# A change to a kernel

A Trainium2 kernel in Tile. Each change is traced through the code before it is run; then its result is given, and at the end why.

## The inputs

From the reference program:

~~~python
D_MODEL = 1024
BATCH = 1
SEQ = 512
DEPTH = 2
CHUNK = 64
N_META = 16
D_MIX = D_MODEL
D_POOL = D_MIX // 4
D_CONV = D_MIX // 4
D_RET = D_MIX - D_POOL - D_CONV
POOL_WINDOWS = (2, 4, 8, 16)
N_POOL_GROUPS = len(POOL_WINDOWS)
POOL_GROUP = D_POOL // N_POOL_GROUPS
CONV_WIDTH = 31
RET_HEADS = 4
RET_HEAD_DIM = D_RET // RET_HEADS
ROPE_BASE = 10000.0
D_FF = ((8 * D_MODEL // 3 + 63) // 64) * 64
D_IN = D_POOL + 2 * D_CONV + 4 * D_RET
DEEPNORM_ALPHA = (2.0 * DEPTH) ** 0.25
DEEPNORM_BETA = (8.0 * DEPTH) ** -0.25
LN_EPS = 1e-5
kernel_name = "hybrid_pool_conv_retention_deepnorm_trunk"
_drawn_inputs = setup_inputs
def setup_inputs(seed: int = 0) -> dict:
    key = jax.random.key(seed)
    ks = jax.random.split(key, 24)
    nrm = lambda k, shape, s: jax.random.normal(k, shape, jnp.float32) * s
    ones_n = lambda k, shape: 1.0 + 0.05 * jax.random.normal(k, shape, jnp.float32)
    return {
        "x": nrm(ks[0], (BATCH, SEQ, D_MODEL), 1.0),
        "meta": nrm(ks[1], (N_META, D_MODEL), 1.0),
        "ln_in_g": ones_n(ks[2], (D_MODEL,)),
        "ln_in_b": nrm(ks[3], (D_MODEL,), 0.02),
        "ffn1_w13": nrm(ks[4], (DEPTH, D_MODEL, 2 * D_FF), D_MODEL ** -0.5),
        "ffn1_w2": nrm(ks[5], (DEPTH, D_FF, D_MODEL), DEEPNORM_BETA * D_FF ** -0.5),
        "w_in": nrm(ks[6], (DEPTH, D_MODEL, D_IN), D_MODEL ** -0.5),
        "pool_w": nrm(ks[7], (DEPTH, N_POOL_GROUPS, POOL_GROUP, POOL_GROUP), POOL_GROUP ** -0.5),
        "pool_scale": ones_n(ks[8], (DEPTH, D_POOL)),
        "conv_dw": nrm(ks[9], (DEPTH, CONV_WIDTH, D_CONV), CONV_WIDTH ** -0.5),
        "conv_db": nrm(ks[10], (DEPTH, D_CONV), 0.02),
        "conv_ln_g": ones_n(ks[11], (DEPTH, D_CONV)),
        "conv_ln_b": nrm(ks[12], (DEPTH, D_CONV), 0.02),
        "conv_pw": nrm(ks[13], (DEPTH, D_CONV, D_CONV), D_CONV ** -0.5),
        "ret_gn_g": ones_n(ks[14], (DEPTH, D_RET)),
        "w_out": nrm(ks[15], (DEPTH, D_MIX, D_MODEL), DEEPNORM_BETA * D_MIX ** -0.5),
        "ffn2_w13": nrm(ks[16], (DEPTH, D_MODEL, 2 * D_FF), D_MODEL ** -0.5),
        "ffn2_w2": nrm(ks[17], (DEPTH, D_FF, D_MODEL), DEEPNORM_BETA * D_FF ** -0.5),
        "ln_g": ones_n(ks[18], (DEPTH, 3, D_MODEL)),
        "ln_b": nrm(ks[19], (DEPTH, 3, D_MODEL), 0.02),
    }
def setup_inputs(seed=0):
    import zlib
    import numpy as np
    out = dict(_drawn_inputs(seed))
    spreads = {}
    factors = {'ln_in_b': 2.774,
     'pool_scale': 5.417,
     'conv_db': 8.0,
     'conv_ln_g': 6.151,
     'conv_ln_b': 22.35,
     'ret_gn_g': 5.453}
    for name, (base, spread) in spreads.items():
        noise = np.random.default_rng([zlib.crc32(name.encode()), seed]).standard_normal(out[name].shape)
        drawn = base * np.exp(spread * noise) if base else spread * noise
        out[name] = __import__('jax').numpy.asarray(drawn.astype(out[name].dtype))
    for name, factor in factors.items():
        out[name] = (out[name] * factor).astype(out[name].dtype)
    return out
~~~

## The kernel

This version passes the check below. Parts that the changes do not touch are left out, as marked.

~~~python
from contextlib import ExitStack, nullcontext
import numpy as np
import concourse.bass as bass
import concourse.tile as tile
from concourse import mybir
from concourse.masks import make_identity
F32 = mybir.dt.float32
F32R = mybir.dt.float32r
I32 = mybir.dt.int32
AF = mybir.ActivationFunctionType
ALU = mybir.AluOpType
PSUM = bass.MemoryType.PSUM
P = 128
D = 1024
KT = D // P
SEQ = 512
NM = 16
DEPTH = 2
CHUNK = 64
FF = 2752
NU = 21
TAPS = 31
HEADS = 4
WINDOWS = (2, 4, 8, 16)
ALPHA = (2.0 * DEPTH) ** 0.25
EPS = 1e-5
GUESS = -1.8352576891032042e-20
TILES = {"x": 32, "h": 16, "hc": 32, "g": 4, "r2": 2, "sm": 5, "s": 2, "q": 4, "dg": 2}
BANKS = {"acc": 4, "att": 2, "stat": 2}
RAW, WB = 3, 7
SKEW, AHEAD = 6, 3
PACE = (4, 3, 3, 2, 0)
ON_POOL = ("f0a_0", "f0a_1", "f0a_21")
LATE, LATE_W, LATE_B = 3, 2, 2
CA, CB = 256, 272
NT = 272
L = SEQ + NM
V_LNIN = 0
V_LN = 16
V_LAY = V_LN + DEPTH * 3 * 16
V_PER = 2 + 2 + 2 + 2 + 4 + 2 * TAPS
NV = V_LAY + DEPTH * V_PER
PARTS = ([0, 1, 21, 2, 3, 4], list(range(5, 13)), list(range(13, 21)))
def trunk(ctx, tc, a):
    nc = tc.nc
    const = ctx.enter_context(tc.tile_pool(name="const", bufs=1))
    wp = ctx.enter_context(tc.tile_pool(name="wp", bufs=6))
    tp = ctx.enter_context(tc.tile_pool(name="tp", bufs=1))
    sq_pool = ctx.enter_context(tc.tile_pool(name="seqp", bufs=1))
    pp = ctx.enter_context(tc.tile_pool(name="pp", bufs=1, space=PSUM))
    def t(name, tag, dt=F32):
        return tp.tile([P, NT], dt, tag=tag, name=name, bufs=TILES[tag])
    def acc(name, tag="acc"):
        return pp.tile([P, 512], F32, tag=tag, name=name, bufs=BANKS[tag])
    def stat(name):
        return acc(name, "stat")
    def raw(r):
        return r.bitcast(F32)
    vec = const.tile([P, NV], F32, name="vec")
    def col(j, lo=0, hi=P):
        return vec[lo:hi, j : j + 1]
    def weights(src, n, name, e=nc.vector):
        w = wp.tile([P, 1024], F32, tag="raw", name=f"{name}_r", bufs=RAW)
        hi = wp.tile([P, 1024], F32R, tag="hi", name=f"{name}_h", bufs=WB)
        lo = wp.tile([P, 1024], F32R, tag="lo", name=f"{name}_l", bufs=WB)
        nc.sync.dma_start(out=w[:, :n], in_=src)
        nc.scalar.copy(out=hi[:, :n], in_=w[:, :n])
        for c in range(0, n, 512):
            sl = slice(c, min(c + 512, n))
            e.tensor_tensor(out=lo[:, sl], in0=w[:, sl], in1=raw(hi[:, sl]), op=ALU.subtract)
        return hi, lo
    def split(src, n, name, tag="hc"):
        hi, lo = t(f"{name}_h", tag, F32R), t(f"{name}_l", tag, F32R)
        nc.scalar.copy(out=hi[:, :n], in_=src)
        nc.vector.tensor_tensor(out=lo[:, :n], in0=src, in1=raw(hi[:, :n]), op=ALU.subtract)
        return hi, lo
    def mm3(out, w, x, start, stop):
        (wh, wl), (xh, xl) = w, x
        nc.tensor.matmul(out, lhsT=wh, rhs=xh, start=start, stop=False)
        nc.tensor.matmul(out, lhsT=wh, rhs=xl, start=False, stop=False)
        nc.tensor.matmul(out, lhsT=wl, rhs=xh, start=False, stop=stop)
    def at(pair, sl):
        return pair[0][:, sl], pair[1][:, sl]
    ident = const.tile([P, P], F32, name="ident")
    make_identity(nc, ident)
    ident_r = const.tile([P, P], F32R, name="ident_r")
    nc.scalar.copy(out=ident_r, in_=ident)
    ones = {}
    for n in (D, 256, P, 1):
        ones[n] = const.tile([P, 1 if n == P else P], F32, name=f"ones{n}")
        nc.vector.memset(ones[n], 1.0 / n)
    h = [[None, None] for _ in range(KT)]
    xs = [[None, None] for _ in range(KT)]
    bits = const.tile([P, 2], I32, name="bits")
    nc.vector.memset(bits[:, 0:1], 1)
    nc.vector.memset(bits[:, 1:2], -1)
    def inv_root(var, p, k, name):
        v, y, w, g = (sq_pool.tile([P, 4], F32, tag=f"nw{i}", name=f"{name}_{i}", bufs=3) for i in "vywg")
# ... lines 99 to 105 left out
        for i in range(3):
            nc.vector.scalar_tensor_tensor(out=w, in0=g, scalar=-0.5 * GUESS, in1=y, op0=ALU.mult, op1=ALU.mult)
            nc.vector.scalar_tensor_tensor(out=y, in0=w, scalar=1.5, in1=y, op0=ALU.add, op1=ALU.mult)
            if i < 2:
                nc.vector.scalar_tensor_tensor(out=g, in0=w, scalar=1.5, in1=g, op0=ALU.add, op1=ALU.mult)
        return y
    def inv_root_by_row(var, p, k, name):
        y = inv_root(var, p, k, name)
        nc.vector.tensor_scalar(out=y, in0=y, scalar1=GUESS, scalar2=None, op0=ALU.mult)
        return y
    rooted = {}
    def inv_var(squares, n, width, name):
        k = {256: 2, 264: 3, 272: 4}[n]
        b = n // k
        rs = stat(f"{name}_rs")
        var = rs[:, NT : NT + 4]
        for j in range(k):
            nc.tensor.matmul(var[:b, j : j + 1], lhsT=squares[:, j * b : (j + 1) * b], rhs=ones[width][:, 0:1], start=True, stop=True)
        y = inv_root(var[:b, :k], b, k, name)
        diag = t(f"{name}_dg", "dg")
        rooted["last"] = nc.vector.scalar_tensor_tensor(
            out=diag[:b, :n].rearrange("p (k b) -> p k b", k=k), in0=ident[:b, :b].unsqueeze(1).to_broadcast([b, k, b]), scalar=GUESS,
            in1=y.unsqueeze(2).to_broadcast([b, k, b]), op0=ALU.mult, op1=ALU.mult,
        ).ins
        return rs, diag[:b, :n]
    def inv_spread(made, n, name):
        rs, diag = made
        nc.tensor.matmul(rs[:, :n], lhsT=ones[1][: diag.shape[0], :], rhs=diag, start=True, stop=True)
        return rs[:, :n]
    def moments(mv, parts, name):
        st = sq_pool.tile([P, 4, 6], F32, tag="bn", name=f"{name}_st", bufs=4)
        n = mv.shape[0]
        for j, y in enumerate(parts):
            nc.vector.bn_stats(out=st[:n, j, :], in_=y)
        return nc.vector.bn_aggr(out=mv, in_=st[:n, : len(parts)]).ins
    tok = []
    for tt in range(5):
        y = wp.tile([P, 1024], F32, tag="hi" if tt < 3 else "lo", name=f"xtok{tt}", bufs=WB)
        tok.append(y[: NM if tt == 4 else P])
    def load_tokens(tts):
        for tt in tts:
            for c in range(0, D, 512):
                sl = slice(c, c + 512)
                nc.sync.dma_start(out=tok[tt][:, sl], in_=a["meta"][:, sl] if tt == 4 else a["x"][tt * P : (tt + 1) * P, sl])
    rows = [[], []]
    entered = {}
    def enter(s):
        group = ((0, 1), (2, 3, 4))[s]
        k = len(group)
        mv = sq_pool.tile([P, 3, 2], F32, tag="mv2", name=f"in{s}_mv", bufs=2)
        if s:
            nc.gpsimd.memset(mv[:, 2, :], 0.0)
        with tc.issue_after(entered["last"]) if s else nullcontext():
            for i, tt in enumerate(group):
                moments(mv[: tok[tt].shape[0], i, :], [tok[tt][:, :512], tok[tt][:, 512:]], f"in{tt}")
        rs = inv_root_by_row(mv[:, :k, 1], P, k, f"in{s}")
        nb = sq_pool.tile([P, 3], F32, tag="nb", name=f"in{s}_nb", bufs=2)[:, :k]
        last = nc.vector.scalar_tensor_tensor(out=nb, in0=mv[:, :k, 0], scalar=-1.0, in1=rs, op0=ALU.mult, op1=ALU.mult)
        for c in range(0, D, 512):
            for i, tt in enumerate(group):
                p, y = tok[tt].shape[0], tok[tt][:, c : c + 512]
                if i == 0:
                    last = nc.vector.tensor_scalar(out=y, in0=y, scalar1=mv[:p, i, 0:1], scalar2=rs[:p, i : i + 1], op0=ALU.subtract, op1=ALU.mult)
                else:
                    nc.scalar.activation(y, y, AF.Identity, scale=rs[:p, i : i + 1], bias=nb[:p, i : i + 1])
        entered["last"] = last.ins
        rows[s] = [(tok[tt], tok[tt].shape[0]) for tt in group]
    def turn(s):
        n = (CA, CB)[s]
        for m in range(KT):
            ps = acc(f"tr{s}_{m}", "stat" if m % 2 else "att")
            c0 = 0
            for y, p in rows[s]:
                nc.tensor.transpose(out=ps[:, c0 : c0 + p], in_=y[:, m * P : (m + 1) * P], identity=ident[:p, :p])
                c0 += p
            x0 = t(f"x0_{m}_{s}", "h")
            hi, lo = t(f"x0_{m}_{s}_h", "x", F32R), t(f"x0_{m}_{s}_l", "x", F32R)
            g_, b_ = col(V_LNIN + m), col(V_LNIN + 8 + m)
            if m % 2:
                nc.scalar.activation(x0[:, :n], ps[:, :n], AF.Identity, scale=g_, bias=b_)
            else:
                nc.vector.tensor_scalar(out=x0[:, :n], in0=ps[:, :n], scalar1=g_, scalar2=b_, op0=ALU.mult, op1=ALU.add)
            nc.scalar.copy(out=hi[:, :n], in_=x0[:, :n])
            e = nc.gpsimd if m % 2 else nc.vector
            e.tensor_tensor(out=lo[:, :n], in0=x0[:, :n], in1=raw(hi[:, :n]), op=ALU.subtract)
            xs[m][s] = (hi, lo)
    def center(tiles, n, width, name):
        s = tiles[0]
        if len(tiles) > 1:
            s = t(f"{name}_s", "s")
            nc.gpsimd.tensor_tensor(out=s[:, :n], in0=tiles[0][:, :n], in1=tiles[1][:, :n], op=ALU.add)
            for i, y in enumerate(tiles[2:]):
                e = nc.vector if i == len(tiles) - 3 else nc.gpsimd
                e.tensor_tensor(out=s[:, :n], in0=s[:, :n], in1=y[:, :n], op=ALU.add)
        mean = stat(f"{name}_mean")
        nc.tensor.matmul(mean[:, :n], lhsT=ones[width], rhs=s[:, :n], start=True, stop=True)
        k = len(tiles)
        early = k // 2 if k > 2 else 0
        ss, q = [], []
        for i, y in enumerate(tiles):
            nc.vector.tensor_tensor(out=y[:, :n], in0=y[:, :n], in1=mean[:, :n], op=ALU.subtract)
            q.append(t(f"{name}_q{i}", "q"))
            nc.scalar.activation(q[i][:, :n], y[:, :n], AF.Square)
            if i == early or i == 0:
                ss.append(q[i])
            else:
                e = nc.gpsimd if i < early else nc.vector
                e.tensor_tensor(out=ss[-1][:, :n], in0=ss[-1][:, :n], in1=q[i][:, :n], op=ALU.add)
        if early:
            nc.vector.tensor_tensor(out=ss[0][:, :n], in0=ss[0][:, :n], in1=ss[1][:, :n], op=ALU.add)
        return inv_spread(inv_var(ss[0], n, width, name), n, name)
    def norm_stats(s, n, name):
        return center([h[m][s] for m in range(KT)], n, D, name)
    def norm_apply(s, n, rs, v, ms, name):
        for m in ms:
            y = h[m][s]
            nc.vector.scalar_tensor_tensor(out=y[:, :n], in0=y[:, :n], scalar=col(v + m), in1=rs, op0=ALU.mult, op1=ALU.mult)
            hi, lo = t(f"{name}_x{m}h", "x", F32R), t(f"{name}_x{m}l", "x", F32R)
            if m % 2:
                nc.scalar.activation(y[:, :n], y[:, :n], AF.Identity, bias=col(v + 8 + m))
                nc.scalar.copy(out=hi[:, :n], in_=y[:, :n])
                nc.gpsimd.tensor_tensor(out=lo[:, :n], in0=y[:, :n], in1=raw(hi[:, :n]), op=ALU.subtract)
            else:
                nc.scalar.activation(hi[:, :n], y[:, :n], AF.Identity, bias=col(v + 8 + m))
                nc.vector.scalar_tensor_tensor(out=lo[:, :n], in0=y[:, :n], scalar=col(v + 8 + m), in1=raw(hi[:, :n]), op0=ALU.add, op1=ALU.subtract)
            xs[m][s] = (hi, lo)
    def residual(m, s, n, ps, first):
        if first:
            h[m][s] = t(f"h{m}_{s}", "h")
            y = h[m][s][:, :n]
            xh, xl = xs[m][s]
            nc.vector.scalar_tensor_tensor(out=y, in0=raw(xh[:, :n]), scalar=ALPHA, in1=ps, op0=ALU.mult, op1=ALU.add)
            nc.vector.scalar_tensor_tensor(out=y, in0=raw(xl[:, :n]), scalar=ALPHA, in1=y, op0=ALU.mult, op1=ALU.add)
        else:
            y = h[m][s][:, :n]
            nc.vector.tensor_tensor(out=y, in0=y, in1=ps, op=ALU.add)
    def normed(n, step, ns, v, name):
        for s in range(2):
            for m in range(n - SKEW):
                step(m, s)
        for m in range(n - SKEW, n):
            step(m, 0)
        ra = norm_stats(0, ns[0], f"{name}0")
        first = rooted["first"] = rooted["last"]
        norm_apply(0, ns[0], ra, v, range(4), f"{name}0")
        for m in range(n - SKEW, n):
            with tc.issue_after(first) if m >= n - LATE else nullcontext():
                step(m, 1)
        rb = norm_stats(1, ns[1], f"{name}1")
        rooted["second"] = rooted["last"]
        norm_apply(0, ns[0], ra, v, range(4, KT), f"{name}0")
        norm_apply(1, ns[1], rb, v, range(KT), f"{name}1")
    def in_two(jobs, first, between={}):
        for s in range(2):
            for i, j in enumerate(jobs[:first]):
                if (i, s) in between:
                    between[i, s]()
                yield j, s
        for j in jobs[first:]:
            yield j, 0
            yield j, 1
    def project(ws, s, n, name):
        ps = [acc(f"{name}_{i}") for i in range(len(ws))]
        for k in range(KT):
            for w, p_ in zip(ws, ps):
                mm3(p_[:, :n], at(w, slice(k * P, (k + 1) * P)), at(xs[k][s], slice(0, n)), k == 0, k == KT - 1)
        return ps
    def unit_weights(u, src, name):
        e = nc.gpsimd if name in ON_POOL else nc.vector
        if u == 21:
            return [weights(src["q"], 1024, f"{name}w", e)]
        return [weights(src["p"][u, 0], 1024, f"{name}a"), weights(src["p"][u, 1], 1024, f"{name}u", e)]
    def hidden(u, w, s, n, name):
        ps = project(w, s, n, f"{name}p{s}")
# ... lines 280 to 292 left out
        return split(g[:, :n], n, f"{name}x{s}")
    def hidden_part(part, src, ns, name, between={}):
        hid, w = {}, {}
        for u, s in in_two(PARTS[part], AHEAD if part == 0 else 0, between):
            if s == 0:
                i = PARTS[part].index(u)
                late = part == 0 and "first" in rooted and i >= LATE_W
                with tc.issue_after(rooted["second" if i >= LATE_B else "first"]) if late else nullcontext():
                    w[u] = unit_weights(u, src, f"{name}_{u}")
                hid[u] = []
            hid[u].append(hidden(u, w[u], s, ns[s], f"{name}_{u}"))
        return hid
    def stacked(src, n, name):
        w = wp.tile([P, 1024], F32, tag="raw", name=f"{name}_r", bufs=RAW)
        tmp = wp.tile([P, 1024], F32R, tag="lo", name=f"{name}_t", bufs=WB)
        st = wp.tile([P, 1024], F32R, tag="hi", name=f"{name}_s", bufs=WB)
        nc.sync.dma_start(out=w[:64, :n], in_=src)
        entered["ffn"] = nc.sync.dma_start(out=w[64:, :n], in_=src).ins
        nc.scalar.copy(out=tmp[64:, :n], in_=w[64:, :n])
        nc.scalar.copy(out=st[:64, :n], in_=w[:64, :n])
        nc.vector.tensor_tensor(out=st[64:, :n], in0=w[64:, :n], in1=raw(tmp[64:, :n]), op=ALU.subtract)
        return st
    def ffn(i, l, ns, name, v, between={}):
        src = {"p": a[f"w13p_{i}"][l], "q": a[f"w13q_{i}"][l]}
        w2 = a[f"w2_{i}"][l]
        for part, units in enumerate(PARTS):
            hid = hidden_part(part, src, ns, name, between if part == 0 else {})
            if part == 0:
                w2s = stacked(a[f"w2s_{i}"][l], D, f"{name}st")
            full = [u for u in units if u != 21]
            nk = len(full)
            w = {}
            def step(m, s):
                n = ns[s]
                if s == 0:
                    w[m] = weights(w2[m, :, full[0] * P : (full[0] + nk) * P], nk * P, f"{name}_o{part}_{m}")
                ps = acc(f"{name}_y{part}_{m}_{s}")
                for j, u in enumerate(full):
                    mm3(ps[:, :n], at(w[m], slice(j * P, (j + 1) * P)), at(hid[u][s], slice(0, n)), j == 0, part != 0 and j == nk - 1)
                if part == 0:
                    st = w2s[:, m * P : (m + 1) * P]
                    nc.tensor.matmul(ps[:, :n], lhsT=st, rhs=hid[21][s][0][:, :n], start=False, stop=False)
                    nc.tensor.matmul(ps[:, :n], lhsT=st, rhs=hid[21][s][1][:, :n], start=False, stop=True)
                residual(m, s, n, ps[:, :n], part == 0)
            if part == len(PARTS) - 1:
                normed(KT, step, ns, v, f"{name}_ln")
            else:
                for m in range(KT):
                    step(m, 0)
                    step(m, 1)
    cosb = const.tile([P, 2, NT], F32, name="cosb")
    sinb = const.tile([P, 2, NT], F32, name="sinb")
    dec = const.tile([P, HEADS, 384], F32, name="dec")
    decm = const.tile([P, 2, NT], F32, name="decm")
    inv_n = const.tile([P, 2, 16], F32, name="inv_n")
    def load_mixer_constants():
        for tl, k in ((cosb, "cosb"), (sinb, "sinb"), (dec, "dec"), (decm, "decm"), (inv_n, "inv_n")):
            nc.sync.dma_start(out=tl, in_=a[k])
    def pieces(s, last):
        if s == 0:
            return [(0, 256, NM)]
        return [(0, 256, NM + 256)] + ([] if last else [(256, NM, 0)])
    def mixer(l, name):
        last = l == DEPTH - 1
        ns = (CA, CB)
        no = (CA, 256) if last else ns
        vb = V_LAY + l * V_PER
        v_ps, v_db, v_cg, v_cb, v_gn, v_dw = (vb + o for o in (0, 2, 4, 6, 8, 12))
        w_in = a["w_in"][l]
        cat = [[None, None] for _ in range(KT)]
        pad = TAPS - 1
        ppad = max(WINDOWS) - 1
        ws, seq = {}, {}
        for (kind, c), s in in_two([("u", 0), ("u", 1), ("xp", 0), ("xp", 1)], 3):
            n = ns[s]
            if s == 0:
                tiles = (c, 2 + c) if kind == "u" else (4 + c,)
                ws[kind, c] = [weights(w_in[i], 1024, f"{name}w{i}") for i in tiles]
                p_ = pad if kind == "u" else ppad
                seq[kind, c] = sq_pool.tile([P, p_ + L], F32, tag=kind, name=f"{name}{kind}{c}", bufs=2)
                nc.gpsimd.memset(seq[kind, c][:, :p_], 0.0)
# ... lines 374 to 383 left out
        us, xp = ([seq[kind, c] for c in range(2)] for kind in ("u", "xp"))
        ys = [sq_pool.tile([P, L], F32, tag="y", name=f"{name}y{c}", bufs=2) for c in range(2)]
        def conv_taps():
            for k in range(TAPS):
                for c in range(2):
                    src, wk = us[c][:, k : k + L], col(v_dw + c * TAPS + k)
                    if k == 0:
                        nc.vector.tensor_scalar(out=ys[c], in0=src, scalar1=wk, scalar2=col(v_db + c), op0=ALU.mult, op1=ALU.add)
                    else:
                        nc.vector.scalar_tensor_tensor(out=ys[c], in0=src, scalar=wk, in1=ys[c], op0=ALU.mult, op1=ALU.add)
                    yield
        def conv_norm():
            for q in range(2):
                sl = slice(q * 264, (q + 1) * 264)
                rs = center([y[:, sl] for y in ys], 264, 256, f"{name}cl{q}")
                for c in range(2):
                    nc.vector.scalar_tensor_tensor(out=ys[c][:, sl], in0=ys[c][:, sl], scalar=col(v_cg + c), in1=rs, op0=ALU.mult, op1=ALU.mult)
                    nc.scalar.activation(ys[c][:, sl], ys[c][:, sl], AF.Silu, bias=col(v_cb + c))
        def conv_tail():
            for s in range(2):
                n = no[s]
                for m in range(2):
                    ps = acc(f"{name}cp{m}{s}", "att")
                    for c0, ww, p0 in pieces(s, last):
                        for k in range(2):
                            nc.tensor.matmul(ps[:, c0 : c0 + ww], lhsT=wpw[k][:, m * P : (m + 1) * P], rhs=ys[k][:, p0 : p0 + ww], start=k == 0, stop=k == 1)
                    cat[2 + m][s] = split(ps[:, :n], n, f"{name}cat{2 + m}{s}")
        def pool_windows(c):
            x_ = xp[c]
            cur, w_, W = x_, 1, ppad + L
            while w_ < WINDOWS[2 * c + 1]:
                b = 0 if w_ < WINDOWS[2 * c] else 64
                dst = sq_pool.tile([P, W], F32, tag="sm", name=f"{name}sm{c}_{w_}", bufs=2)
# ... lines 417 to 424 left out
            nc.vector.scalar_tensor_tensor(
                out=y[:, 16:], in0=cur[:, ppad + 16 :], scalar=inv_n[:, c, 15:16], in1=y[:, 16:], op0=ALU.mult, op1=ALU.subtract
            )
            return y
        def pool_tail(c, y):
            for s in range(2):
                n = no[s]
                ps = acc(f"{name}plp{c}{s}", "att")
                for c0, ww, p0 in pieces(s, last):
                    nc.tensor.matmul(ps[:, c0 : c0 + ww], lhsT=wpl[:, c * P : (c + 1) * P], rhs=y[:, p0 : p0 + ww], start=True, stop=True)
                ch, cl = t(f"{name}cat{c}{s}h", "hc", F32R), t(f"{name}cat{c}{s}l", "hc", F32R)
                nc.scalar.activation(ch[:, :n], ps[:, :n], AF.Identity, scale=col(v_ps + c))
                nc.vector.scalar_tensor_tensor(out=cl[:, :n], in0=ps[:, :n], scalar=col(v_ps + c), in1=raw(ch[:, :n]), op0=ALU.mult, op1=ALU.subtract)
                cat[c][s] = (ch, cl)
        vt = {}
        wv = [weights(a["w_v"][l, j], 1024, f"{name}wv{j}") for j in range(4)]
        for tt in range(5):
            n = NM if tt == 4 else P
            s, c0 = (0, tt * P) if tt < 2 else (1, (tt - 2) * P)
            ps = acc(f"{name}v{tt}")
            for k in range(KT):
                xh, xl = at(xs[k][s], slice(c0, c0 + n))
                wh, wl = at(wv[k // 2], slice((k % 2) * 512, (k % 2 + 1) * 512))
                nc.tensor.matmul(ps[:n], lhsT=xh, rhs=wh, start=k == 0, stop=False)
                nc.tensor.matmul(ps[:n], lhsT=xh, rhs=wl, start=False, stop=False)
                nc.tensor.matmul(ps[:n], lhsT=xl, rhs=wh, start=False, stop=k == KT - 1)
            mu = sq_pool.tile([P, HEADS], F32, tag="vmu", name=f"{name}vmu{tt}", bufs=2)
            nc.vector.tensor_reduce(out=mu[:n], in_=ps[:n].rearrange("p (h e) -> p h e", h=HEADS), axis=mybir.AxisListType.X, op=ALU.add)
            nc.vector.tensor_scalar(out=mu[:n], in0=mu[:n], scalar1=-1.0 / P, scalar2=None, op0=ALU.mult)
            for hd in range(HEADS):
                if hd % 2 == 0:
                    vc = t(f"{name}vc{tt}{hd}", "h")
                sl = slice((hd % 2) * P, (hd % 2 + 1) * P)
                nc.scalar.activation(vc[:n, sl], ps[:n, hd * P : (hd + 1) * P], AF.Identity, bias=mu[:n, hd : hd + 1])
                vt[tt, hd] = vc[:n, sl]
        wpl, *wpw = (t(f"{name}{i}", "h") for i in ("wpl", "pw0", "pw1"))
        nc.sync.dma_start(out=wpl[:, :256], in_=a["poolw"][l])
        for k in range(2):
            nc.sync.dma_start(out=wpw[k][:, :256], in_=a["pw"][l][:, k * 256 : (k + 1) * 256])
        def rotary(ps, s, n, nm):
            r, r2 = t(f"{nm}r", "hc"), t(f"{nm}r2", "r2")
            nc.scalar.copy(out=r2[0:64, :n], in_=ps[64:128, :n])
            nc.scalar.copy(out=r2[64:128, :n], in_=ps[0:64, :n])
            nc.vector.tensor_tensor(out=r[:, :n], in0=ps[:, :n], in1=cosb[:, s, :n], op=ALU.mult)
            nc.vector.tensor_tensor(out=r2[:, :n], in0=r2[:, :n], in1=sinb[:, s, :n], op=ALU.mult)
            nc.vector.tensor_tensor(out=r[:, :n], in0=r[:, :n], in1=r2[:, :n], op=ALU.add)
            return r
        def blocks(s):
            yield 4, 1, 256, NM, 0, no[s]
            for tt in range(2 * s + 2):
                c0 = max(0, tt * P - 256 * s)
                yield tt, tt // 2, (tt % 2) * P, P, c0, 256 - c0
        def scores(hd, s, kk, qq):
            out = []
            for tt, ks, kc, kn, c0, cw in blocks(s):
                sc = acc(f"{name}sc{hd}{s}{tt}", "att")
                nc.tensor.matmul(sc[:kn, :cw], lhsT=kk[ks][:, kc : kc + kn], rhs=qq[s][:, c0 : c0 + cw], start=True, stop=True)
                sm = t(f"{name}sm{hd}{s}{tt}", "sm")
                r0 = 256 * s + c0 - tt * P
                if tt < 4 and r0 > P:
                    g128 = (1.0 - 2.0 ** (-5 - hd)) ** P
# ... lines 486 to 493 left out
        def values(hd, s, sms, g):
            n = no[s]
            o = acc(f"{name}o{hd}{s}")
            for i, (v, sm, c0, cw) in enumerate(sms):
                nc.tensor.matmul(o[:, c0 : c0 + cw], lhsT=v, rhs=sm, start=i == 0, stop=i == len(sms) - 1)
            sqo = t(f"{name}sqo{hd}{s}", "q")
            nc.scalar.activation(sqo[:, :n], o[:, :n], AF.Square)
            nc.vector.scalar_tensor_tensor(out=g[:, :n], in0=o[:, :n], scalar=col(v_gn + hd), in1=g[:, :n], op0=ALU.mult, op1=ALU.mult)
            return sqo
        def attend(hd, kk, qq, gg):
# ... lines 504 to 515 left out
            yield
        def finish(hd, s, g, rs):
            n = no[s]
            nc.vector.tensor_tensor(out=g[:, :n], in0=g[:, :n], in1=rs, op=ALU.mult)
            cat[4 + hd][s] = split(g[:, :n], n, f"{name}cat{4 + hd}{s}")
        def gate(hd, s, gg, w):
            (ps,) = project([w], s, no[s], f"{name}gp{hd}{s}")
            g = t(f"{name}gs{hd}{s}", "g")
            nc.scalar.activation(g[:, : no[s]], ps[:, : no[s]], AF.Silu)
            gg.append(g)
        w = {}
        def out_step(m, s):
            n = no[s]
            if s == 0:
                w[m] = weights(a["w_out"][l, m], 1024, f"{name}wo{m}")
            ps = acc(f"{name}mo{m}{s}")
            for k in range(KT - 1):
                mm3(ps[:, :n], at(w[m], slice(k * P, (k + 1) * P)), at(cat[k][s], slice(0, n)), k == 0, False)
            yield
            mm3(ps[:, :n], at(w[m], slice((KT - 1) * P, D)), at(cat[KT - 1][s], slice(0, n)), False, True)
            residual(m, s, n, ps[:, :n], True)
            yield
        def work(hd, before):
            if hd < HEADS:
                wk = weights(w_in[10 + hd], 1024, f"{name}wk{hd}")
                kq = [], []
                for s, n in enumerate(ns):
                    kq[0].append(rotary(project([wk], s, n, f"{name}kp{hd}{s}")[0], s, n, f"{name}k{hd}{s}"))
                    yield
            if before:
                wg = weights(w_in[14 + hd - 1], 1024, f"{name}wg{hd - 1}")
                for s in range(2):
                    gate(hd - 1, s, before[3], wg)
                    yield
            if hd < HEADS:
                wq = weights(w_in[6 + hd], 1024, f"{name}wq{hd}")
                for s, n in enumerate(no):
                    kq[1].append(rotary(project([wq], s, n, f"{name}qp{hd}{s}")[0], s, n, f"{name}q{hd}{s}"))
                    yield
                current[:] = [hd, kq[0], kq[1], []]
        current = []
        begun = {}
        taps = conv_taps()
        pool_y = {}
        for hd in range(HEADS + 1):
# ... lines 561 to 582 left out
            for _ in steps:
                pass
        def step(m, s):
            for _ in begun.pop((m, s), None) or out_step(m, s):
                pass
        normed(KT, step, no, V_LN + (3 * l + 1) * 16, f"{name}_ln")
    def last_ffn(l, name):
        ns = (CA, 256)
        src = {"p": a["w13p_1"][l], "q": a["w13q_1"][l]}
        def turned(name):
            yt = [[t(f"yt{tt}{j}", "h") for j in range(4)] for tt in range(4)]
            for tt in range(4):
                for q in range(2):
                    ps = acc(f"{name}tr{tt}{q}")
                    for j in range(4):
                        m = 4 * q + j
                        for p_ in range(2):
                            lhs = xs[m][tt // 2][p_][:, (tt % 2) * P : (tt % 2 + 1) * P]
                            nc.tensor.matmul(ps[:, j * P : (j + 1) * P], lhsT=lhs, rhs=ident_r, start=p_ == 0, stop=p_ == 1)
                    for j in range(2):
                        nc.scalar.activation(yt[tt][2 * q + j][:, :256], ps[:, j * 256 : (j + 1) * 256], AF.Copy, scale=ALPHA)
            return yt
        done = 0
        for part, units in enumerate(PARTS):
# ... lines 607 to 612 left out
            for ch in range(2):
# ... lines 614 to 617 left out
                ps = [acc(f"{name}o{ch}{tt}") for tt in range(4)]
                def step(i, tt, c=0, cw=512, out=None):
                    o = ps[tt] if out is None else out
                    ts = slice((tt % 2) * P, (tt % 2 + 1) * P)
                    if i < 0:
                        for p_ in range(2):
                            nc.tensor.matmul(o, lhsT=hid[21][tt // 2][p_][:, ts], rhs=w2s[:, ch * 512 : (ch + 1) * 512], start=p_ == 0, stop=False)
                        return
                    wh, wl = at(w[i // 2], slice((i % 2) * 512 + c, (i % 2) * 512 + c + cw))
                    hh, hl = at(hid[full[i]][tt // 2], ts)
                    nc.tensor.matmul(o, lhsT=hh, rhs=wh, start=part > 0 and i == 0, stop=False)
                    nc.tensor.matmul(o, lhsT=hh, rhs=wl, start=False, stop=False)
                    nc.tensor.matmul(o, lhsT=hl, rhs=wh, start=False, stop=i == nk - 1)
                def add(tt, j, o):
                    y = yt[tt][2 * ch + j]
                    nc.vector.tensor_tensor(out=y[:, :256], in0=y[:, :256], in1=o, op=ALU.add)
# ... lines 634 to 662 left out
        def measure(tt):
            mvs.append(sq_pool.tile([P, 2], F32, tag="mv", name=f"{name}mv{tt}", bufs=2))
            met.append(moments(mvs[tt], [yt[tt][j][:, :256] for j in range(4)], f"{name}{tt}"))
        def root(tt):
            rss.append(inv_root_by_row(mvs[tt][:, 1:2], P, 1, f"{name}rs{tt}"))
        def scale(tt):
            for j, y in enumerate(yt[tt]):
                if tt == 1:
                    break
                nc.vector.scalar_tensor_tensor(out=y[:, :256], in0=y[:, :256], scalar=mvs[tt][:, 0:1], in1=gb[0][j][:, :256], op0=ALU.subtract, op1=ALU.mult)
        def leave(tt):
            g_, b_ = gb
            if tt == 1:
                nb = sq_pool.tile([P, 3], F32, tag="nb", name=f"{name}nb", bufs=2)[:, :1]
                nc.vector.scalar_tensor_tensor(out=nb, in0=mvs[tt][:, 0:1], scalar=-1.0, in1=rss[tt], op0=ALU.mult, op1=ALU.mult)
            for j in range(4):
                y = yt[tt][j][:, :256]
                if tt == 1:
                    nc.scalar.activation(y, y, AF.Identity, scale=rss[tt], bias=nb)
                    nc.gpsimd.tensor_tensor(out=y, in0=y, in1=g_[j][:, :256], op=ALU.mult)
                    nc.gpsimd.tensor_tensor(out=y, in0=y, in1=b_[j][:, :256], op=ALU.add)
                elif (tt, j) in ((2, 1), (2, 3), (3, 3)):
                    nc.scalar.mul(y, y, rss[tt])
                    nc.gpsimd.tensor_tensor(out=y, in0=y, in1=b_[j][:, :256], op=ALU.add)
                else:
                    nc.vector.scalar_tensor_tensor(out=y, in0=y, scalar=rss[tt], in1=b_[j][:, :256], op0=ALU.mult, op1=ALU.add)
                (nc.sync if j % 2 else nc.scalar).dma_start(out=a["out"][tt * P : (tt + 1) * P, j * 256 : (j + 1) * 256], in_=y)
        for tt in range(4):
            measure(tt)
# ... lines 692 to 695 left out
            scale(tt)
            if tt != 2:
                leave(tt)
    load_tokens((0, 1))
    nc.sync.dma_start(out=vec, in_=a["vec"])
    enter(0)
    turn(0)
    for l in range(DEPTH):
        ffn(0, l, (CA, CB), f"f{l}a", V_LN + 3 * l * 16, {(1, 0): lambda: (load_tokens((2, 3)), load_tokens((4,)), enter(1)), (0, 1): lambda: turn(1)} if l == 0 else {})
        if l == 0:
            with tc.issue_after(entered["ffn"]):
                load_mixer_constants()
        mixer(l, f"m{l}")
        if l < DEPTH - 1:
            ffn(1, l, (CA, CB), f"f{l}b", V_LN + (3 * l + 2) * 16)
        else:
            last_ffn(l, f"f{l}b")
def tables():
    f = np.float32
    pos = np.concatenate([np.arange(NM, L), np.arange(NM)]).astype(f)
    inv = (10000.0 ** (-np.arange(0, P, 2, dtype=np.float64) / P)).astype(f)
    ang = (pos[None, :] * inv[:, None]).astype(np.float64)
    cos, sin = np.cos(ang).astype(f), np.sin(ang).astype(f)
    cosb = np.zeros((P, 2, NT), f)
    sinb = np.zeros((P, 2, NT), f)
    for s, (c0, n) in enumerate(((0, CA), (CA, CB))):
        cosb[:64, s, :n] = cosb[64:, s, :n] = cos[:, c0 : c0 + n]
        sinb[:64, s, :n] = -sin[:, c0 : c0 + n]
        sinb[64:, s, :n] = sin[:, c0 : c0 + n]
    gam = 1.0 - 2.0 ** (-5.0 - np.arange(HEADS))
    scale = P ** -0.5
    j, r = np.arange(P)[:, None], np.arange(384)[None, :]
    see = r // CHUNK >= j // CHUNK
    dec = np.stack([np.where(see, g ** np.abs(r - j), 0.0) * scale for g in gam], 1).astype(f)
    j = np.arange(NM)[:, None]
    decm = np.zeros((P, 2, NT), f)
    p = pos.astype(np.int64)[None, :]
    for i, g in enumerate(gam):
        d = (g ** np.abs(p - j) * scale).astype(f)
        decm[32 * i : 32 * i + NM, 0, :CA] = d[:, :CA]
        decm[32 * i : 32 * i + NM, 1, :CB] = d[:, CA:]
    inv_n = np.zeros((P, 2, 16), f)
    for g, w in enumerate(WINDOWS):
        inv_n[(g % 2) * 64 : (g % 2) * 64 + 64, g // 2] = 1.0 / np.minimum(np.arange(16) + 1, w)
    return dict(cosb=cosb, sinb=sinb, dec=dec, decm=decm, inv_n=inv_n)
def lay_out(i):
    A = {k: np.asarray(v) for k, v in i.items()}
    o = {"x": A["x"][0], "meta": A["meta"]}
    cols = lambda v: v.reshape(-1, P).T
    vec = [cols(A["ln_in_g"]), cols(A["ln_in_b"])]
    for l in range(DEPTH):
# ... lines 747 to 753 left out
    tiles = lambda w: w.reshape(w.shape[0], KT, P, -1, P).transpose(0, 3, 2, 1, 4).reshape(w.shape[0], -1, P, KT * P)
# ... lines 755 to 780 left out
def kernel(**inputs):
# ... lines 782 to 785 left out
    aps = {
        k: nc.dram_tensor(f"in_{k}", v.shape, mybir.dt.from_np(v.dtype), kind="ExternalInput").ap()
        for k, v in arrays.items()
    }
    aps["out"] = nc.dram_tensor("out_0", (SEQ, D), F32, kind="ExternalOutput").ap()
# ... lines 791 to 795 left out
~~~

## The check

Each version is built for the chip and then run in the instruction-level simulator with its race detector on. The run must end, and the outputs must be finite and agree with the reference within bounds. A version can fail by a data race, a semaphore race, a deadlock, NaN or inf, wrong values, a read of memory that it has not written, or a refusal by the build. The simulator fills memory that was never written with NaN and refuses most reads of bytes that still belong to an earlier tile. Tile gives a tile its slot at its first write; tiles of one tag take their slots in the order in which the code first writes them, while other ready work may be reordered; a deadlock over slots is found when the kernel is built.

## Change 1, to the kernel above

~~~diff
--- before.py
+++ after.py
@@ -32,8 +32,8 @@
 PACE = (4, 3, 3, 2, 0)
 ON_POOL = ("f0a_0", "f0a_1", "f0a_21")
 LATE, LATE_W, LATE_B = 3, 2, 2
-CA, CB = 256, 272
-NT = 272
+HM = NM // 2
+NT = 256 + HM
 L = SEQ + NM
 V_LNIN = 0
 V_LN = 16
@@ -115,7 +115,7 @@
         return y
     rooted = {}
     def inv_var(squares, n, width, name):
-        k = {256: 2, 264: 3, 272: 4}[n]
+        k = {256: 2, 264: 3}[n]
         b = n // k
         rs = stat(f"{name}_rs")
         var = rs[:, NT : NT + 4]
@@ -139,39 +139,43 @@
             nc.vector.bn_stats(out=st[:n, j, :], in_=y)
         return nc.vector.bn_aggr(out=mv, in_=st[:n, : len(parts)]).ins
     tok = []
-    for tt in range(5):
-        y = wp.tile([P, 1024], F32, tag="hi" if tt < 3 else "lo", name=f"xtok{tt}", bufs=WB)
-        tok.append(y[: NM if tt == 4 else P])
+    for tt in range(6):
+        y = wp.tile([P, 1024], F32, tag="hi" if tt % 2 else "lo", name=f"xtok{tt}", bufs=WB)
+        tok.append(y[: HM if tt >= 4 else P])
     def load_tokens(tts):
         for tt in tts:
+            if tt >= 4:
+                nc.sync.dma_start(out=tok[tt], in_=a["meta"][(tt - 4) * HM : (tt - 3) * HM, :])
+                continue
             for c in range(0, D, 512):
                 sl = slice(c, c + 512)
-                nc.sync.dma_start(out=tok[tt][:, sl], in_=a["meta"][:, sl] if tt == 4 else a["x"][tt * P : (tt + 1) * P, sl])
+                nc.sync.dma_start(out=tok[tt][:, sl], in_=a["x"][tt * P : (tt + 1) * P, sl])
     rows = [[], []]
     entered = {}
     def enter(s):
-        group = ((0, 1), (2, 3, 4))[s]
-        k = len(group)
+        group = (2 * s, 2 * s + 1, 4 + s)
         mv = sq_pool.tile([P, 3, 2], F32, tag="mv2", name=f"in{s}_mv", bufs=2)
-        if s:
-            nc.gpsimd.memset(mv[:, 2, :], 0.0)
+        nc.gpsimd.memset(mv[:, 2, :], 0.0)
         with tc.issue_after(entered["last"]) if s else nullcontext():
-            for i, tt in enumerate(group):
+            for i in (2, 0, 1):
+                tt = group[i]
                 moments(mv[: tok[tt].shape[0], i, :], [tok[tt][:, :512], tok[tt][:, 512:]], f"in{tt}")
-        rs = inv_root_by_row(mv[:, :k, 1], P, k, f"in{s}")
-        nb = sq_pool.tile([P, 3], F32, tag="nb", name=f"in{s}_nb", bufs=2)[:, :k]
-        last = nc.vector.scalar_tensor_tensor(out=nb, in0=mv[:, :k, 0], scalar=-1.0, in1=rs, op0=ALU.mult, op1=ALU.mult)
+        rs = inv_root_by_row(mv[:, :, 1], P, 3, f"in{s}")
+        nb = sq_pool.tile([P, 3], F32, tag="nb", name=f"in{s}_nb", bufs=2)
+        last = nc.vector.scalar_tensor_tensor(out=nb, in0=mv[:, :, 0], scalar=-1.0, in1=rs, op0=ALU.mult, op1=ALU.mult)
         for c in range(0, D, 512):
             for i, tt in enumerate(group):
                 p, y = tok[tt].shape[0], tok[tt][:, c : c + 512]
                 if i == 0:
                     last = nc.vector.tensor_scalar(out=y, in0=y, scalar1=mv[:p, i, 0:1], scalar2=rs[:p, i : i + 1], op0=ALU.subtract, op1=ALU.mult)
+                elif i == 2:
+                    nc.gpsimd.tensor_scalar(out=y, in0=y, scalar1=mv[:p, i, 0:1], scalar2=rs[:p, i : i + 1], op0=ALU.subtract, op1=ALU.mult)
                 else:
                     nc.scalar.activation(y, y, AF.Identity, scale=rs[:p, i : i + 1], bias=nb[:p, i : i + 1])
         entered["last"] = last.ins
         rows[s] = [(tok[tt], tok[tt].shape[0]) for tt in group]
     def turn(s):
-        n = (CA, CB)[s]
+        n = NT
         for m in range(KT):
             ps = acc(f"tr{s}_{m}", "stat" if m % 2 else "att")
             c0 = 0
@@ -189,6 +193,7 @@
             e = nc.gpsimd if m % 2 else nc.vector
             e.tensor_tensor(out=lo[:, :n], in0=x0[:, :n], in1=raw(hi[:, :n]), op=ALU.subtract)
             xs[m][s] = (hi, lo)
+            h[m][s] = x0
     def center(tiles, n, width, name):
         s = tiles[0]
         if len(tiles) > 1:
@@ -227,17 +232,14 @@
                 nc.gpsimd.tensor_tensor(out=lo[:, :n], in0=y[:, :n], in1=raw(hi[:, :n]), op=ALU.subtract)
             else:
                 nc.scalar.activation(hi[:, :n], y[:, :n], AF.Identity, bias=col(v + 8 + m))
-                nc.vector.scalar_tensor_tensor(out=lo[:, :n], in0=y[:, :n], scalar=col(v + 8 + m), in1=raw(hi[:, :n]), op0=ALU.add, op1=ALU.subtract)
+                nc.scalar.activation(y[:, :n], y[:, :n], AF.Identity, bias=col(v + 8 + m))
+                nc.vector.tensor_tensor(out=lo[:, :n], in0=y[:, :n], in1=raw(hi[:, :n]), op=ALU.subtract)
             xs[m][s] = (hi, lo)
     def residual(m, s, n, ps, first):
+        y = h[m][s][:, :n]
         if first:
-            h[m][s] = t(f"h{m}_{s}", "h")
-            y = h[m][s][:, :n]
-            xh, xl = xs[m][s]
-            nc.vector.scalar_tensor_tensor(out=y, in0=raw(xh[:, :n]), scalar=ALPHA, in1=ps, op0=ALU.mult, op1=ALU.add)
-            nc.vector.scalar_tensor_tensor(out=y, in0=raw(xl[:, :n]), scalar=ALPHA, in1=y, op0=ALU.mult, op1=ALU.add)
+            nc.vector.scalar_tensor_tensor(out=y, in0=y, scalar=ALPHA, in1=ps, op0=ALU.mult, op1=ALU.add)
         else:
-            y = h[m][s][:, :n]
             nc.vector.tensor_tensor(out=y, in0=y, in1=ps, op=ALU.add)
     def normed(n, step, ns, v, name):
         for s in range(2):
@@ -349,13 +351,11 @@
         for tl, k in ((cosb, "cosb"), (sinb, "sinb"), (dec, "dec"), (decm, "decm"), (inv_n, "inv_n")):
             nc.sync.dma_start(out=tl, in_=a[k])
     def pieces(s, last):
-        if s == 0:
-            return [(0, 256, NM)]
-        return [(0, 256, NM + 256)] + ([] if last else [(256, NM, 0)])
+        return [(0, 256, NM + 256 * s)] + ([] if last else [(256, HM, HM * s)])
     def mixer(l, name):
         last = l == DEPTH - 1
-        ns = (CA, CB)
-        no = (CA, 256) if last else ns
+        ns = (NT, NT)
+        no = (256, 256) if last else ns
         vb = V_LAY + l * V_PER
         v_ps, v_db, v_cg, v_cb, v_gn, v_dw = (vb + o for o in (0, 2, 4, 6, 8, 12))
         w_in = a["w_in"][l]
@@ -436,14 +436,20 @@
                 nc.scalar.activation(ch[:, :n], ps[:, :n], AF.Identity, scale=col(v_ps + c))
                 nc.vector.scalar_tensor_tensor(out=cl[:, :n], in0=ps[:, :n], scalar=col(v_ps + c), in1=raw(ch[:, :n]), op0=ALU.mult, op1=ALU.subtract)
                 cat[c][s] = (ch, cl)
+        xm = []
+        for k in range(KT):
+            pair = sq_pool.tile([P, 2, NM], F32R, tag="xm", name=f"{name}xm{k}", bufs=KT)
+            for p_ in range(2):
+                for s in range(2):
+                    nc.gpsimd.tensor_copy(raw(pair[:, p_, s * HM : (s + 1) * HM]), raw(xs[k][s][p_][:, 256:NT]))
+            xm.append((pair[:, 0, :], pair[:, 1, :]))
         vt = {}
         wv = [weights(a["w_v"][l, j], 1024, f"{name}wv{j}") for j in range(4)]
         for tt in range(5):
             n = NM if tt == 4 else P
-            s, c0 = (0, tt * P) if tt < 2 else (1, (tt - 2) * P)
             ps = acc(f"{name}v{tt}")
             for k in range(KT):
-                xh, xl = at(xs[k][s], slice(c0, c0 + n))
+                xh, xl = xm[k] if tt == 4 else at(xs[k][tt // 2], slice(tt % 2 * P, (tt % 2 + 1) * P))
                 wh, wl = at(wv[k // 2], slice((k % 2) * 512, (k % 2 + 1) * 512))
                 nc.tensor.matmul(ps[:n], lhsT=xh, rhs=wh, start=k == 0, stop=False)
                 nc.tensor.matmul(ps[:n], lhsT=xh, rhs=wl, start=False, stop=False)
@@ -470,7 +476,7 @@
             nc.vector.tensor_tensor(out=r[:, :n], in0=r[:, :n], in1=r2[:, :n], op=ALU.add)
             return r
         def blocks(s):
-            yield 4, 1, 256, NM, 0, no[s]
+            yield 4, 2, 0, NM, 0, no[s]
             for tt in range(2 * s + 2):
                 c0 = max(0, tt * P - 256 * s)
                 yield tt, tt // 2, (tt % 2) * P, P, c0, 256 - c0
@@ -539,9 +545,12 @@
             if hd < HEADS:
                 wk = weights(w_in[10 + hd], 1024, f"{name}wk{hd}")
                 kq = [], []
+                km = sq_pool.tile([P, NM], F32, tag="km", name=f"{name}km{hd}", bufs=2)
                 for s, n in enumerate(ns):
                     kq[0].append(rotary(project([wk], s, n, f"{name}kp{hd}{s}")[0], s, n, f"{name}k{hd}{s}"))
+                    nc.gpsimd.tensor_copy(km[:, s * HM : (s + 1) * HM], kq[0][s][:, 256:NT])
                     yield
+                kq[0].append(km)
             if before:
                 wg = weights(w_in[14 + hd - 1], 1024, f"{name}wg{hd - 1}")
                 for s in range(2):
@@ -587,7 +596,7 @@
                 pass
         normed(KT, step, no, V_LN + (3 * l + 1) * 16, f"{name}_ln")
     def last_ffn(l, name):
-        ns = (CA, 256)
+        ns = (256, 256)
         src = {"p": a["w13p_1"][l], "q": a["w13q_1"][l]}
         def turned(name):
             yt = [[t(f"yt{tt}{j}", "h") for j in range(4)] for tt in range(4)]
@@ -696,32 +705,34 @@
             scale(tt)
             if tt != 2:
                 leave(tt)
-    load_tokens((0, 1))
+    load_tokens((4, 0, 1))
     nc.sync.dma_start(out=vec, in_=a["vec"])
     enter(0)
     turn(0)
     for l in range(DEPTH):
-        ffn(0, l, (CA, CB), f"f{l}a", V_LN + 3 * l * 16, {(1, 0): lambda: (load_tokens((2, 3)), load_tokens((4,)), enter(1)), (0, 1): lambda: turn(1)} if l == 0 else {})
+        ffn(0, l, (NT, NT), f"f{l}a", V_LN + 3 * l * 16, {(1, 0): lambda: (load_tokens((2, 3, 5)), enter(1)), (0, 1): lambda: turn(1)} if l == 0 else {})
         if l == 0:
             with tc.issue_after(entered["ffn"]):
                 load_mixer_constants()
         mixer(l, f"m{l}")
         if l < DEPTH - 1:
-            ffn(1, l, (CA, CB), f"f{l}b", V_LN + (3 * l + 2) * 16)
+            ffn(1, l, (NT, NT), f"f{l}b", V_LN + (3 * l + 2) * 16)
         else:
             last_ffn(l, f"f{l}b")
 def tables():
     f = np.float32
-    pos = np.concatenate([np.arange(NM, L), np.arange(NM)]).astype(f)
+    of_half = [np.concatenate([np.arange(256) + NM + 256 * s, np.arange(HM) + HM * s]) for s in range(2)]
+    pos = np.concatenate(of_half).astype(f)
     inv = (10000.0 ** (-np.arange(0, P, 2, dtype=np.float64) / P)).astype(f)
     ang = (pos[None, :] * inv[:, None]).astype(np.float64)
     cos, sin = np.cos(ang).astype(f), np.sin(ang).astype(f)
     cosb = np.zeros((P, 2, NT), f)
     sinb = np.zeros((P, 2, NT), f)
-    for s, (c0, n) in enumerate(((0, CA), (CA, CB))):
-        cosb[:64, s, :n] = cosb[64:, s, :n] = cos[:, c0 : c0 + n]
-        sinb[:64, s, :n] = -sin[:, c0 : c0 + n]
-        sinb[64:, s, :n] = sin[:, c0 : c0 + n]
+    for s in range(2):
+        of = slice(s * NT, (s + 1) * NT)
+        cosb[:64, s] = cosb[64:, s] = cos[:, of]
+        sinb[:64, s] = -sin[:, of]
+        sinb[64:, s] = sin[:, of]
     gam = 1.0 - 2.0 ** (-5.0 - np.arange(HEADS))
     scale = P ** -0.5
     j, r = np.arange(P)[:, None], np.arange(384)[None, :]
@@ -732,8 +743,7 @@
     p = pos.astype(np.int64)[None, :]
     for i, g in enumerate(gam):
         d = (g ** np.abs(p - j) * scale).astype(f)
-        decm[32 * i : 32 * i + NM, 0, :CA] = d[:, :CA]
-        decm[32 * i : 32 * i + NM, 1, :CB] = d[:, CA:]
+        decm[32 * i : 32 * i + NM] = d.reshape(NM, 2, NT)
     inv_n = np.zeros((P, 2, 16), f)
     for g, w in enumerate(WINDOWS):
         inv_n[(g % 2) * 64 : (g % 2) * 64 + 64, g // 2] = 1.0 / np.minimum(np.arange(16) + 1, w)
~~~

### Trace

1. Hunks, in order.
- Constants: `CA, CB` go, `HM = 8`, `NT = 264`; every `t()` tile narrows to 264 columns.
- `inv_var`: key 272 removed.
- `tok`: six tiles, tags `lo`/`hi` alternating; tiles 4 and 5 hold 8 meta rows each.
- `enter`: groups (0,1,4) and (2,3,5); memset of `mv[:, 2, :]` for both; a GpSimd `tensor_scalar` for the meta rows.
- `turn`: `n = NT`; `h[m][s] = x0`, tag `h`.
- `norm_apply`: even `m` also adds the bias into `y`; `lo` comes from `y - hi`.
- `residual`: no new `h` tile; `y` is updated in place.
- `pieces`, `ns`, `no`: both halves 264; when last, `no` is 256 and `pieces` drops the meta piece.
- `xm`: new tag, F32R `[P, 2, 16]`, `bufs=KT`, written by GpSimd through `raw`, read as `lhsT` for `tt == 4`.
- `blocks`: meta key block becomes `kk[2]`, column 0.
- `work`: new tag `km`, F32 `[P, 16]`, `bufs=2`.
- `last_ffn`, driver, `tables`: widths, load order, positions per half.

2. Widths. `inv_var` is reached with n = 264 (k = 3, b = 88) or 256 (k = 2, b = 128). `var = rs[:, 264:268]` lies beyond `rs[:, :n]` and inside 512 columns. In `turn`, transposes fill columns 0, 128, 256 up to 264, all of `ps[:, :n]`. These indices hold.

3. Entry. `load_tokens((4, 0, 1))` writes the three tiles of `enter(0)` before it. The memset covers partitions 8..127 of `mv[:, 2, :]`, and `bn_aggr` writes `mv[:8, 2, :]`, so `mv[:, :, 1]` is fully written. The GpSimd `tensor_scalar` has SBUF operands only. Tag `lo` holds tok 0, 2, 4 and `hi` holds tok 1, 3, 5, three each. Tok 2, 3, 5 are first written at `(1, 0)` and freed by `turn(1)` at `(0, 1)`. By then units 0, 1, 21 hold 2 + 2 + 1 = 5 slots per tag. Tok 0, 4, 1 are freed by `turn(0)`. So `hi` has 5 + 2 = 7 and `lo` has 5 + 1 = 6 against `WB = 7`: it fits.

4. Are the new residual values right? After `norm_apply`, `y` holds scale·x̂ + bias for odd `m` as before and now for even `m`, where `hi` is taken before the in-place add and `lo` after it. `ALPHA * y + ps` then equals the old hi/lo sum. In the last mixer `no = 256` reads the first 256 of 264 written columns. The arithmetic closes.

5. Meta layout. `pieces(s)` maps columns 256..264 to sequence positions `8s..8s+8`, matching `of_half`. `d` is `[16, 528]`, reshaped `[16, 2, 264]`, half by half. `km[:, 0:8]` and `km[:, 8:16]` come from rotated keys at positions 0..7 and 8..15, matching `j = arange(NM)`. Meta queries see only block 4, whose width is `no[s]`, while token blocks stop at column 256. Lines 374-383, 486-493, 504-515 and 561-582 are left out and are not judged.

6. `xm`. `pair` is declared F32R but written as `raw(pair[...])`, an F32 view, by `nc.gpsimd.tensor_copy`, then read by matmul as F32R. Every other F32R tile in the printed code is written under its F32R name. Does the build accept an F32R matmul operand whose writer has an F32 output? The Trainium skill does not say. The data side is covered: all 16 columns of both planes are written before `tt == 4`. This stays an open possibility of refusal, not a finding.

7. Lifetime of tag `h`. `TILES["h"] = 16`, and `h[m][s]` has 8 × 2 = 16 entries. In the old code `x0` died after its `lo` subtract, and the `h` tiles made by `residual(first=True)` died at the `norm_apply` that closed the block. The mixer's out-step then made fresh ones. So the tag was empty in the body of the mixer, and that is where `vc`, `wpl`, `pw0`, `pw1` used it: `vc` gives 5 × 2 = 10 tiles, plus 3, total 13 ≤ 16, consistent with the constant.

8. The new lifetime. `turn(0)` writes 8 `x0` tiles and `turn(1)` writes 8 more: slots 16 of 16. `h[m][s] = x0` is the only assignment left, since `h[m][s] = t(f"h{m}_{s}", "h")` is removed. Each tile is accessed in `ffn` (`residual`, `norm_stats`, `norm_apply`), again in `out_step` through `residual(m, s, n, ps[:, :n], True)`, and on through `f0b`, `f1a` and mixer `m1`. A tile is released only after all its accessors, so the earliest release is `norm_apply` in `m1_ln`.

9. The seventeenth tile. In mixer `m0`, trip `tt = 0, hd = 0` runs `vc = t(f"{name}vc{tt}{hd}", "h")` and its first write `nc.scalar.activation(vc[:n, sl], ps[:n, ...], AF.Identity, bias=mu[...])`. It needs an `h` slot, and all 16 are held. Can one come free without this write? Follow tile `h[0][0]`:
- Its later accessor is `residual` in `out_step(0, 0)` of `m0`, which reads `ps` of `mo00`.
- That `ps` accumulates `cat[k][0]` for k = 0..7.
- `cat[4 + hd][s]` comes from `finish`, on `g`, which `values` multiplies by `o`.
- `o` is `nc.tensor.matmul(o[...], lhsT=v, rhs=sm)`. The line putting `vt` into `sms` is left out, but `vt` holds the only value tiles.

So the release waits on `vc`, and `vc` waits on a release. Every one of the 16 tiles has such a `residual`, so none can break the cycle.

10. The same cycle without the unseen lines. `wpl, *wpw = (t(f"{name}{i}", "h") ...)` are written by `nc.sync.dma_start`. `pool_tail` uses `lhsT=wpl[...]` to make `cat[c][s]`, and `conv_tail` uses `wpw[k]` to make `cat[2 + m][s]`. `out_step` reads `cat[0][s]` at k = 0 before `residual` touches `h[m][s]`. All these lines are printed. Demand on the tag in the mixer reaches 16 + 13 = 29 against 16 slots.

11. Remaining places. In `last_ffn`, `turned` takes 16 `h` tiles from `xs` after `m1_ln` frees the residual tiles, and the left-out lines 607-612, 614-617 and 634-662 decide the rest; this lies after the cycle. `km` with `bufs=2` is read by `scores` of one head while the next is written, which two slots allow. `xm` costs 8 × 128 B per partition and `km` 2 × 64 B, while the `t()` tiles shrink, so space is no concern.

12. Weighing. The slot cycle on tag `h` (steps 8-10) follows from printed lines and holds on every schedule; a deadlock over slots is found when the kernel is built, at scheduling, so nothing is simulated. The F32-view write into `xm` (step 6) is only a possible refusal, resting on a rule that is not stated, and ranks below. The forecast is a deadlock at the first `vc` write of mixer `m0`.

Verdict before the run: it deadlocks (chance of passing: 2 in 100).

### Result

The version deadlocked.

~~~text
DeadlockException: Deadlock detected!
Tile m1xp0_16168 (needed by I-16169, InstMemset from kernel.py::373) is waiting for a slot of tag 'xp' of pool 'seqp' (bufs=2); all of that tag's slots are held by m0xp0_4798, m0xp1_4969.
Tile m0wg0_h_5551 (needed by I-5554, InstTensorCopy from kernel.py::67) is waiting for a slot of tag 'hi' of pool 'wp' (bufs=7); all of that tag's slots are held by m0wk0_h_5282, m0wk1_h_5459, m0wq0_h_5364, m0wv0_h_5068, m0wv1_h_5075, m0wv2_h_5082, m0wv3_h_5089.
Tile m0vc00_5123 (needed by I-5124, InstActivation from kernel.py::464) is waiting for a slot of tag 'h' of pool 'tp' (bufs=16); all of that tag's slots are held by x0_0_0_148, x0_0_1_455, x0_1_0_158, x0_1_1_465, x0_2_0_168, x0_2_1_475, x0_3_0_178, x0_3_1_485, x0_4_0_188, x0_4_1_495, x0_5_0_198, x0_5_1_505, x0_6_0_208, x0_6_1_515, x0_7_0_218, x0_7_1_525.
Tile m0wg1_r_5904 (needed by I-5907, InstDMACopy from kernel.py::66) is waiting for a slot of tag 'raw' of pool 'wp' (bufs=3); all of that tag's slots are held by m0wg0_r_5550, m0wk2_r_5784, m0wq1_r_5674.
Tile m0vmu2_5188 (needed by I-5189, InstTensorReduce from kernel.py::458) is waiting for a slot of tag 'vmu' of pool 'seqp' (bufs=2); all of that tag's slots are held by m0vmu0_5120, m0vmu1_5154.
Tile m0v4_5231 (needed by I-5232, InstMatmult from kernel.py::454) is waiting for a slot of tag 'acc' of pool 'pp' (bufs=4); all of that tag's slots are held by m0v0_5095, m0v1_5129, m0v2_5163, m0v3_5197.
If the tiles on a line above must be live at the same time, raise bufs= for their tag or give some of them another tag.
  line 801, in kernel: with tile.TileContext(nc) as tc, ExitStack() as ctx:
~~~

## Trying a fix

Steps 7-10 found this fault. All 16 `h` slots sit with `x0_0_0`..`x0_7_1`, while `m0vc00` asks for a seventeenth; the other lines fit queues behind it. The mixer must rebuild its residual, since 13 more tiles exceed SBUF. Step 6's F32 write also becomes F32R.

~~~diff
--- before.py
+++ after.py
@@ -236,7 +236,13 @@
                 nc.vector.tensor_tensor(out=lo[:, :n], in0=y[:, :n], in1=raw(hi[:, :n]), op=ALU.subtract)
             xs[m][s] = (hi, lo)
-    def residual(m, s, n, ps, first):
+    def residual(m, s, n, ps, first, fresh=False):
+        if fresh:
+            h[m][s] = t(f"h{m}_{s}", "h")
         y = h[m][s][:, :n]
-        if first:
+        if fresh:
+            xh, xl = xs[m][s]
+            nc.vector.scalar_tensor_tensor(out=y, in0=raw(xh[:, :n]), scalar=ALPHA, in1=ps, op0=ALU.mult, op1=ALU.add)
+            nc.vector.scalar_tensor_tensor(out=y, in0=raw(xl[:, :n]), scalar=ALPHA, in1=y, op0=ALU.mult, op1=ALU.add)
+        elif first:
             nc.vector.scalar_tensor_tensor(out=y, in0=y, scalar=ALPHA, in1=ps, op0=ALU.mult, op1=ALU.add)
         else:
@@ -442,5 +448,5 @@
             for p_ in range(2):
                 for s in range(2):
-                    nc.gpsimd.tensor_copy(raw(pair[:, p_, s * HM : (s + 1) * HM]), raw(xs[k][s][p_][:, 256:NT]))
+                    nc.gpsimd.tensor_copy(pair[:, p_, s * HM : (s + 1) * HM], raw(xs[k][s][p_][:, 256:NT]))
             xm.append((pair[:, 0, :], pair[:, 1, :]))
         vt = {}
@@ -540,5 +546,5 @@
             yield
             mm3(ps[:, :n], at(w[m], slice((KT - 1) * P, D)), at(cat[KT - 1][s], slice(0, n)), False, True)
-            residual(m, s, n, ps[:, :n], True)
+            residual(m, s, n, ps[:, :n], True, True)
             yield
         def work(hd, before):
~~~

The old `h` tiles now end at the feed-forward `norm_apply`, so 13 mixer tiles fit in 16 slots and fresh residual tiles follow as in the passing kernel. Both feed-forward residuals stay in place, and no `bufs` count grows. The remaining risks are the build's view of the GpSimd copy into F32R, which has a printed precedent in `turn`, and left-out lines that may assume the old meta layout. A pass is likelier than not. Chance of passing: 80 in 100.

The patched version passed the check.

The run confirms that the cycle on `h` is gone; the patched version was not run on a chip. It cures the fault but gives up the in-place residual in both mixers. "Both feed-forward residuals" is false: `ffn` runs as `f0a`, `f0b` and `f1a`. "Must rebuild" is too strong: the SBUF total rules out 13 more slots, not every other placement. The F32R write was not tested alone, so its need is unproven.

## Why change 1 failed

A slot is released only after its tile's last accessor. When tiles fill all the slots of a tag, they must not all wait, for an access that they still have to make, on a further tile of that tag. The limit is `"h": 16` in `TILES`. In the original kernel the `h` tiles had their last access in `norm_apply` before the mixer, which left 16 slots for 10 + 3 = 13 tiles; the fresh residual tiles could follow as those were released.

On a chip. The build stops while the instructions are being ordered, so no program exists and nothing reaches a chip.

The trace in hindsight. The forecast was right. Steps 8 to 10 decided it and hold. Step 9 leaned on the left-out line that puts `vt` into `sms`; step 10 closed the cycle on printed lines. Step 11 rested partly on left-out lines. Step 6's doubt stays open: the failing version stopped while its instructions were being ordered, and the patched version writes `pair` under its F32R name, so no run tested the write through `raw`.

To carry over. When a change keeps tiles alive longer, here by updating the residual in place instead of allocating anew, recount the tag's peak of live tiles against its `bufs`, including every other tile of that tag first written inside the new lifetime. Once the slots are full, a cycle closes if every held tile has a later access that depends on a newcomer still without a slot; one held tile that can be released without it lets in only the next newcomer, and the same test then applies to the rest.
